# Two transformer layers with attention, gated feed-forward, pooling and RMS norms

A Trainium2 kernel in raw Bass, and a series of changes to it. Each change is traced through the code, then its result is given.

The Python code builds one in-order list of instructions per engine (`PE`, `SCA`, `VEC`, `POOL`, `SP`), and `play` issues each list inside one block with semaphore waits derived from tokens. `Weights` streams fp32 chunks by DMA into three RAW slots and splits each into a high part (SCA) and a low part (VEC) in four WH/WL slots; `mm3` then forms a product from three matmuls. Generators such as `nat_proj`, `rope` and `group_norm` interleave projection, evacuation, attention and normalisation work. The eight PSUM banks are shared by all phases, and `bank_free` holds the tokens of the last evacuation of each. `row_rstd` takes sums over partitions with ONES matmuls, and POOL raises the scaled sums to a power.

## The inputs

The reference program's inputs, by name, type and shape:

~~~text
x: float32 [1, 512, 1024]
norm_mix_pre: float32 [1, 1024]
w_in: float32 [1, 1024, 1536]
q_norm_a: float32 [1, 64]
k_norm_a: float32 [1, 64]
sink_b: float32 [1, 8]
group_norm_a: float32 [1, 512]
group_norm_b: float32 [1, 512]
w_out: float32 [1, 1024, 1024]
norm_mix_post: float32 [1, 1024]
norm_ffn_pre: float32 [1, 1024]
w_gate: float32 [1, 1024, 2816]
w_up: float32 [1, 1024, 2816]
w_down: float32 [1, 2816, 1024]
norm_ffn_post: float32 [1, 1024]
norm1_g_2: float32 [1, 1024]
w_in_2: float32 [1, 1024, 2056]
b_forget_2: float32 [1, 8]
w_pool_2: float32 [1, 4, 128, 128]
pool_scale_2: float32 [1, 512]
w_out_2: float32 [1, 1024, 1024]
norm2_g_2: float32 [1, 1024]
w_gate_2: float32 [1, 1024, 2816]
w_up_2: float32 [1, 1024, 2816]
w_down_2: float32 [1, 2816, 1024]
final_g_2: float32 [1024]
~~~

## The kernel

This version passes the check below. Parts that the changes do not touch are left out, as marked.

~~~python
from contextlib import ExitStack
import numpy as np
import concourse.bass as bass
from concourse import mybir
ACT = mybir.ActivationFunctionType
ALU = mybir.AluOpType
AX = mybir.AxisListType
F32 = mybir.dt.float32
F32R = mybir.dt.float32r
BF16 = mybir.dt.bfloat16
EPS = 1e-6
NEG = -3.0e38
D = 1024
FF = 2816
NF = FF // 128
BASE = 16640
NRAW = 3
NSPLIT = 4
WCOLS = 1056
G_PRE, G_POST, G_FPRE, G_FPOST, G_N1, G_N2, G_A, G_B, G_PS = 0, 8, 16, 24, 32, 40, 48, 52, 56
NG = 60
class Signal:
    def __init__(self, handle):
        self.handle, self.value, self.owner = handle, 0, None
    def up(self, owner, by):
        assert self.owner in (None, owner)
        self.owner = owner
        self.value += by
        return (self, self.value)
class Queue:
    def __init__(self, name):
        self.name, self.ops, self.seen = name, [], {}
    def __call__(self, fn, *waits, sig=None, by=1):
        need = []
        todo = list(waits)
        while todo:
            w = todo.pop()
# ... lines 38 to 48 left out
    def play(self, engine):
        for need, fn, sig, by in self.ops:
            best = {}
            for s, v in need:
                best[s] = max(best.get(s, 0), v)
            for s, v in best.items():
                engine.wait_ge(s.handle, v)
            ins = fn(engine)
            if sig is not None:
                ins.then_inc(sig.handle, by)
# ... lines 59 to 85 left out
def program(nc, x, norm_mix_pre, w_in, q_norm_a, k_norm_a, sink_b, group_norm_a, group_norm_b, w_out,
# ... lines 87 to 91 left out
    def sg(name):
        if name not in signals:
            signals[name] = Signal(ctx.enter_context(nc.semaphore(name)))
        return signals[name]
    PE, SCA, VEC, POOL, SP = (Queue(n) for n in ("pe", "act", "dve", "pool", "sp"))
    def sb(name, shape, dt, off):
        return nc.alloc_sbuf_tensor_at(name, shape, dt, offset=BASE + off)
    o_xt, o_hh, o_hl = 0, 16384, 32768
    XT = sb("XT", [128, 8, 512], F32, o_xt)
    HH = sb("HH", [128, 8, 512], F32R, o_hh)
    HL = sb("HL", [128, 8, 512], F32R, o_hl)
    o_raw = 49152
    RAW = [sb(f"RAW{i}", [128, WCOLS], F32, o_raw + 4224 * i) for i in range(NRAW)]
    o_w = o_raw + 4224 * NRAW
    WH = [sb(f"WH{i}", [128, WCOLS], F32R, o_w + 8448 * i) for i in range(NSPLIT)]
    WL = [sb(f"WL{i}", [128, WCOLS], F32R, o_w + 8448 * i + 4224) for i in range(NSPLIT)]
    o_c = o_w + 8448 * NSPLIT
    cur = [o_c]
    def const(name, shape, dt, nbytes):
        t = sb(name, shape, dt, cur[0])
        cur[0] += (nbytes + 31) // 32 * 32
        return t
    IDENT = const("IDENT", [128, 128], F32, 512)
    ONES = const("ONES", [128, 128], F32, 512)
    UPPER = const("UPPER", [128, 128], F32, 512)
    IDB = const("IDB", [128, 128], BF16, 256)
    MLB = const("MLB", [128, 128], BF16, 256)
    MRB = const("MRB", [128, 128], BF16, 256)
    ONB = const("ONB", [128, 128], BF16, 256)
    GC = const("GC", [128, NG], F32, 240)
    ICNT = const("ICNT", [128, 4, 16], F32, 256)
    SEL = const("SEL", [128, 8], F32R, 32)
    SKB = const("SKB", [128, 8], BF16, 16)
    BF = const("BF", [128, 8], F32, 32)
    HALF = const("HALF", [128, 1], F32, 4)
    RN = const("RN", [128, 4], F32, 16)
    RN8 = const("RN8", [128, 4], F32, 16)
    RT = const("RT", [128, 4], F32, 16)
    SST = const("SST", [128, 4], F32, 16)
    SSH = const("SSH", [128, 16], F32, 64)
    FH16 = const("FH16", [128, 16], F32, 64)
    NM = const("NM", [128, 8], F32, 32)
    DEN = const("DEN", [128, 8], F32, 32)
    RD = const("RD", [128, 8], F32, 32)
    RSC = const("RSC", [128, 12, 8], F32, 384)
    SKF = const("SKF", [128, 8], F32, 32)
    SKT = const("SKT", [128, 8], F32, 32)
    o_r = cur[0]
    REG = 229368 - BASE - o_r
    def rg(name, shape, dt, off):
        t = sb(name, shape, dt, o_r + off)
        n = 4 if dt != BF16 else 2
        for s in shape[1:]:
            n *= s
        assert off + n <= REG, (name, off + n, REG)
        return t
    XN = rg("XN", [128, 4, 1024], F32, 0)
    PTH = [rg(f"PTH{i}", [128, 4, 256], F32R, 8192 * i) for i in range(2)]
    PTL = [rg(f"PTL{i}", [128, 4, 256], F32R, 8192 * i + 4096) for i in range(2)]
    MIX1 = rg("MIX1", [128, 8, 512], F32, 0)
    OR = rg("OR", [128, 8, 512], F32, 16384)
    QS = rg("QS", [128, 8, 512], F32R, 32768)
    K1 = rg("K1", [128, 4, 512], F32R, 49152)
    K2 = rg("K2", [128, 2, 512], F32R, 57344)
    VS = rg("VS", [128, 4, 4, 128], F32R, 61440)
    PR = [rg(f"PR{i}", [128, 516], F32, 69632 + 2080 * i) for i in range(4)]
    OT = [rg(f"OT{i}", [128, 256], F32, 77952 + 1024 * i) for i in range(2)]
    TQ1 = rg("TQ1", [128, 4, 64], F32, 80000)
    TQ2 = rg("TQ2", [128, 4, 64], F32, 81024)
    TAB = rg("TAB", [128, 4, 4, 64], F32, 82048)
    RW = [rg(f"RW{i}", [128, 512], F32, 86144 + 2048 * i) for i in range(2)]
    QRAW = rg("QRAW", [128, 4, 256], F32, 90240)
    WA = rg("WA", [128, 4, 256], F32, 94336)
    WB = rg("WB", [128, 4, 256], F32, 98432)
    KLN = rg("KLN", [128, 4, 256], F32R, 98432)
    STK = rg("STK", [128, 4, 4, 128], F32R, 102528)
    SQ4 = rg("SQ4", [128, 4, 512], F32, 102528)
    GV = rg("GV", [64, 128], F32, 102528)
    CSM = rg("CSM", [128, 456], F32, 104576)
    QKG = rg("QKG", [128, 2, 64], F32, 106496)
    TS = [rg(f"TS{i}", [128, 512], F32, 2048 * i) for i in range(2)]
    TU = [rg(f"TU{i}", [128, 512], F32, 4096 + 2048 * i) for i in range(2)]
    FFH = rg("FFH", [128, NF, 512], F32R, 8192)
    FFL = rg("FFL", [128, NF, 512], F32R, 8192 + 2048 * NF)
    o_n = 8192 + 4096 * NF
    NSQ = [rg(f"NSQ{i}", [128, 512], F32, o_n + 2048 * i) for i in range(2)]
    NSUM = rg("NSUM", [128, 512], F32, o_n + 4096)
    NRP = rg("NRP", [128, 512], F32, o_n + 6144)
    NU = [rg(f"NU{i}", [128, 256], F32, o_n + 8192 + 1024 * i) for i in range(2)]
    NSUM2 = rg("NSUM2", [128, 512], F32, o_n + 10240)
    R2 = rg("R2", [128, 512], F32, o_n + 12288)
    MIX2 = sb("MIX2", [128, 8, 512], F32, o_hl)
    QS2 = rg("QS2", [128, 8, 512], F32R, 16384)
    K1B = rg("K1B", [128, 8, 512], F32R, 32768)
    K2B = rg("K2B", [128, 4, 512], F32R, 49152)
    VSB = rg("VSB", [128, 8, 4, 128], F32R, 57344)
    PRB = [rg(f"PRB{i}", [128, 512], F32, 73728 + 2048 * i) for i in range(4)]
    OTB = [rg(f"OTB{i}", [128, 256], F32, 81920 + 1024 * i) for i in range(2)]
    FLG, FL1, FL2, FL3 = (rg(f"FLG{i}", [128, 4, 8], F32, 81920 + 128 * i) for i in range(4))
    CN = rg("CN", [128, 4, 16], F32R, 82432)
    ORB = rg("ORB", [128, 4, 512], F32, 83968)
    CT = rg("CT", [16, 512], F32R, 92160)
    STK2 = rg("STK2", [128, 4, 4, 128], F32R, 94208)
    KLN2 = rg("KLN2", [128, 4, 256], F32R, 102400)
    AH = [rg(f"AH{i}", [128, 512], F32R, 94208 + 4096 * i if i < 3 else 73728) for i in range(4)]
    AL = [rg(f"AL{i}", [128, 512], F32R, 94208 + 4096 * i + 2048 if i < 3 else 75776) for i in range(4)]
    UR = rg("UR", [128, 4, 512], F32, 16384)
    _pl = [32768, 36864, 49152, 83968]
    PLH = [rg(f"PLH{i}", [128, 512], F32R, _pl[i]) for i in range(4)]
    PLL = [rg(f"PLL{i}", [128, 512], F32R, _pl[i] + 2048) for i in range(4)]
    PS1 = rg("PS1", [128, 512], F32, 57344)
    PS2 = rg("PS2", [128, 512], F32, 59392)
    PDH = rg("PDH", [128, 512], F32R, 61440)
    PDL = rg("PDL", [128, 512], F32R, 63488)
    X3N = sb("X3N", [128, 4, 1024], F32, o_hh)
    YO = sb("YO", [128, 4, 1024], F32, o_hl)
    FG = rg("FG", [128, 1024], F32, o_n)
    JNK = rg("JNK", [128, 512], F32, o_n + 4096)
    SSF = rg("SSF", [128, 8], F32, o_n + 6144)
    SSG = rg("SSG", [128, 4], F32, o_n + 6176)
    RFN = rg("RFN", [128, 4], F32, o_n + 6208)
    B = [ctx.enter_context(nc.psum_tensor(f"B{i}", [128, 512], F32)) for i in range(8)]
    bank_free = [[] for _ in range(8)]
    def f32(ap):
        return ap.bitcast(F32)
    chunks = []
    def wchunk(w, k0, nk, c0, nc_):
        chunks.append(([(w[0, 128 * k0:128 * (k0 + nk), c0:c0 + nc_].rearrange("(k p) c -> p k c", p=128), 0, nc_)],
                       nk, nc_))
    def wchunk2(w, k0, nk, ca, cb):
        chunks.append(([(w[0, 128 * k0:128 * (k0 + nk), c:c + 128].rearrange("(k p) c -> p k c", p=128), 128 * i, 128)
                        for i, c in enumerate((ca, cb))], nk, 256))
# ... lines 224 to 234 left out
    def ffn_chunks(wg, wu, interleave):
        for p in range(NF // 2):
            order = [(w, kh) for kh in range(2) for w in (wg, wu)] if p == 0 and interleave else \
                [(w, kh) for w in (wg, wu) for kh in range(2)]
            for w, kh in order:
                wchunk(w, 4 * kh, 4, 256 * p, 256)
    ffn_chunks(w_gate, w_up, True)
    KD = [(k, min(4, NF - k)) for k in range(0, NF, 4)]
# ... lines 243 to 262 left out
        def __init__(self):
            self.loaded, self.split_n, self.next = 0, 0, 0
            self.dma, self.hi, self.lo, self.free = {}, {}, {}, {}
        def view(self, t, j):
            _, nk, n = chunks[j]
            return t[:, :nk * n].rearrange("p (k c) -> p k c", k=nk)
        def load(self):
            j = self.loaded
            if j >= len(chunks) or (j >= NRAW and j - NRAW >= self.split_n):
                return False
            pieces, nk, n = chunks[j]
            dst = self.view(RAW[j % NRAW], j)
            raw_free = [self.hi[j - NRAW], self.lo[j - NRAW]] if j >= NRAW else None
            for ap, c0, cn in pieces:
                self.dma[j] = SP(lambda e, ap=ap, c0=c0, cn=cn: e.dma_start(dst[:, :, c0:c0 + cn], ap),
                                 raw_free, sig=sg(f"dma_w{j % NRAW}"), by=16)
            self.loaded += 1
            return True
        def split(self):
            j = self.split_n
            if j >= self.loaded or (j >= NSPLIT and (j - NSPLIT) not in self.free):
                return False
            _, nk, n = chunks[j]
            raw, hi, lo = (t[:, :nk * n] for t in (RAW[j % NRAW], WH[j % NSPLIT], WL[j % NSPLIT]))
            slot_free = self.free.get(j - NSPLIT)
            self.hi[j] = SCA(lambda e: e.activation(hi, raw, ACT.Copy), self.dma[j], slot_free, sig=sg("act_w"))
            self.lo[j] = VEC(lambda e: e.tensor_tensor(lo, raw, f32(hi), ALU.subtract), self.hi[j], slot_free,
                             sig=sg("dve_w"))
            self.split_n += 1
            return True
        def ahead(self, n):
            while self.loaded < min(n, len(chunks)) and self.load():
                pass
            while self.split_n < min(n, len(chunks)):
                if not self.split():
                    break
                self.load()
            while self.load():
                pass
        def take(self):
            j = self.next
            self.next += 1
            self.ahead(j + 1)
            self.ahead(j + 3)
            assert self.split_n > j
            return j, self.view(WH[j % NSPLIT], j), self.view(WL[j % NSPLIT], j), [self.hi[j], self.lo[j]]
    W = Weights()
    def mm3(dst, sta, mov, start, stop, *waits, sig=None):
        (sh, sl), (mh, ml) = sta, mov
        PE(lambda e: e.matmul(dst, sh, mh, start=start, stop=False), *waits)
        PE(lambda e: e.matmul(dst, sh, ml, start=False, stop=False))
        return PE(lambda e: e.matmul(dst, sl, mh, start=False, stop=stop), sig=sig)
    def transpose(dst, src, *waits, sig=None):
        n = src.shape[0]
        return PE(lambda e: e.transpose(dst, src, IDENT[0:n, 0:n]), *waits, sig=sig)
    gv_rows = [(G_PRE, norm_mix_pre, 8), (G_POST, norm_mix_post, 8), (G_FPRE, norm_ffn_pre, 8),
               (G_FPOST, norm_ffn_post, 8), (G_N1, norm1_g_2, 8), (G_N2, norm2_g_2, 8),
# ... lines 320 to 345 left out
    ones_ready = POOL(lambda e: e.memset(SKB[:, :], 0.0), sig=cst)
    def half_col(shape):
        return HALF[:, 0:1].to_broadcast(shape)
    gv_t = transpose(B[5][:, 0:NG], GV[0:NG, :], ld_gv, ld_ident, sig=sg("pe_misc"))
    gains = VEC(lambda e: e.tensor_copy(GC[:, :], B[5][:, 0:NG]), gv_t, sig=sg("dve_misc"))
    bank_free[5] = [gains]
    def gcol(g, k):
        return GC[:, g + k:g + k + 1]
# ... lines 354 to 357 left out
    for kt in range(8):
# ... lines 359 to 384 left out
        if kt == 5:
# ... lines 386 to 414 left out
            for s in range(2):
                a, z = 32 * s, 32 * (1 - s)
                tk = VEC(lambda e, a=a, z=z: e.tensor_tensor(
                    TAB[:, 1, :, a:a + 32], TAB[:, 1, :, a:a + 32],
                    QKG[:, 1:2, z:z + 32].to_broadcast([128, 4, 32]), ALU.mult), tq, sig=sg("dve_tab"))
    def nat_rstd(ss_tok):
        a = VEC(lambda e: e.tensor_scalar(RT[:, :], SST[:, :], 1.0 / D, EPS, ALU.mult, ALU.add), ss_tok,
                sig=sg("dve_rn"))
        p = POOL(lambda e: e.tensor_tensor(RN[:, :], RT[:, :], half_col([128, 4]), ALU.pow), a, ones_ready,
                 sig=sg("pool_rn"))
        q = VEC(lambda e: e.tensor_scalar(RN8[:, :], RN[:, :], 0.125, None, ALU.mult), p, sig=sg("dve_rn"))
        return [p, q]
    ss_tok = None
    for b in range(4):
        ss_tok = SCA(lambda e, b=b: e.activation(WA[:, :, :].rearrange("p a c -> p (a c)"), XN[:, b, :], ACT.Square,
                                                 accum_out=SST[:, b:b + 1]), ld_x, ss_tok, sig=sg("act_ss"))
    rn = nat_rstd(ss_tok)
    xn_free = ss_tok
    kv_free = [kv_done]
    t_ring = [2, 3]
    t_count = [0]
    def t_bank():
        bk = t_ring[t_count[0] % 2]
        t_count[0] += 1
        return bk
    class Bag:
        pass
    A = Bag()
    A.q_ready, A.k_ready, A.v_ready = {}, None, None
    A.qraw_free = A.wb_free = A.stk_free = None
    A.qs_free = {}
    def v_evac(banks, vs, r, h0, nh, step, done, waits):
        for bk in sorted({bk for bk, _ in banks}):
            mine = [(b, B[bk][:, off:off + 64 * nh].rearrange("p (h c) -> p h c", c=64))
                    for b, (bank, off) in enumerate(banks) if bank == bk]
            for b, src in mine:
                hi = SCA(lambda e, src=src, b=b: e.activation(vs[:, h0:h0 + nh, b, 0:64], src, ACT.Copy,
                                                              scale=r[:, b:b + 1]), done, waits, sig=sg("act_v"))
            for b, src in mine:
                tok = VEC(lambda e, src=src, b=b: e.scalar_tensor_tensor(
                    vs[:, h0:h0 + nh, b, 64:128], src, r[:, b:b + 1], f32(vs[:, h0:h0 + nh, b, 0:64]),
                    ALU.mult, ALU.subtract), hi, waits, sig=sg("dve_v"))
            bank_free[bk] = [tok]
        return tok
    def rope(kind, banks, done, slot):
        n_a = {"qa": 4, "qb": 0, "k": 2}[kind]
        scale = RN8 if kind == "qb" else RN
        ev = []
        for b in range(4):
            bk, off = banks[b]
            ev.append(SCA(lambda e, bk=bk, off=off, b=b: e.activation(
                QRAW[:, b, :], B[bk][:, off:off + 256], ACT.Copy, scale=scale[:, b:b + 1]),
                done, rn, A.qraw_free, sig=sg("act_q")))
        for b in range(4):
            bank_free[banks[b][0]] = [ev[b]]
        src_t = ev[3]
        yield
# ... lines 472 to 557 left out
        else:
            for i in range(4):
                A.q_ready[slot + i] = done_t
    def nat_proj(banks, hs, res):
        for kh in range(2):
            j, wh, wl, wt = W.take()
# ... lines 564 to 576 left out
    PJ = [(6, 0), (6, 256), (7, 0), (7, 256)]
    def q_group(kind, slot):
        res = []
        yield from nat_proj(PJ, h_ready, res)
        yield from rope(kind, PJ, res[0], slot)
    def drain(gen):
        for _ in gen:
            pass
    KB = [(0, 0), (0, 256), (1, 0), (1, 256)]
    VB = [(2, 0), (2, 256), (3, 0), (3, 256)]
    A.v_ready = v_evac(VB, VS, RN, 0, 4, None, [kv_done], rn)
    A.wb_free = ss_tok
    A.stk_free = [consts, gains]
    kgen = rope("k", KB, [kv_done], 0)
    next(kgen)
    proj0 = q_group("qa", 0)
    for _ in range(17):
        next(proj0)
        next(kgen, None)
    drain(kgen)
    proj1 = q_group("qa", 4)
    steps = 0
    for _ in range(14):
# ... lines 600 to 602 left out
    class Attention:
        LT = 2
        def __init__(self, units, P, OTs, vs):
            self.units, self.P, self.OTs, self.vs = units, P, OTs, vs
            self.npair = 0
        def scores(self, i):
            u = self.units[i]
            u.bank = i % 2
            n = u.n
            dst = B[u.bank]
            w = [bank_free[u.bank], u.ready()]
            PE(lambda e: e.matmul(dst[:, 0:n], u.q, u.k1, start=True, stop=False), w)
            last = not u.extra
            u.s = PE(lambda e: e.matmul(dst[:, 0:n], u.qh, u.k2, start=False, stop=last),
# ... lines 617 to 621 left out
        def maxes(self, i):
            u = self.units[i]
            c = i % 8
            u.max = VEC(lambda e: e.tensor_reduce(NM[:, c:c + 1], B[u.bank][:, 0:u.width], AX.X, ALU.max, negate=True),
                        u.s, self.units[i - 8].exp if i >= 8 else None, sig=sg("dve_max"))
        def exps(self, i):
            u = self.units[i]
            c = i % 8
            p = self.P[i % 4]
            u.exp = SCA(lambda e: e.activation(p[:, 0:u.width], B[u.bank][:, 0:u.width], ACT.Exp, bias=NM[:, c:c + 1],
                                               scale=1.0, accum_out=DEN[:, c:c + 1]),
                        u.max, self.units[i - 4].t if i >= 4 else u.p_free,
                        self.units[i - 8].rec if i >= 8 else None, sig=sg("act_exp"))
            bank_free[u.bank] = [u.exp]
        def norms(self, i):
            u = self.units[i]
            c = i % 8
            p = self.P[i % 4]
            u.rec = VEC(lambda e: e.reciprocal(RD[:, c:c + 1], DEN[:, c:c + 1]), u.exp,
                        self.units[i - 8].norm if i >= 8 else None, sig=sg("dve_rec"))
            u.norm = POOL(lambda e: e.tensor_scalar(p[:, 0:u.n], p[:, 0:u.n], RD[:, c:c + 1], 1.0, ALU.mult, ALU.mult),
                          u.rec, u.exp, sig=sg("pool_p"))
# ... lines 644 to 660 left out
        def values(self, i):
# ... lines 662 to 667 left out
            kbs = sorted(set(range(u0.kb, u0.kb + u0.n // 128)) | set(range(u1.kb, u1.kb + u1.n // 128)))
            def cols(kb):
                has = [u.kb <= kb < u.kb + u.n // 128 for u in (u0, u1)]
                return (0 if has[0] else 128, 256 if has[1] else 128)
# ... lines 672 to 689 left out
        def run(self, fill):
            self.pv_tok, self.ot_free = {}, {}
            n = len(self.units)
            LT = self.LT
# ... lines 694 to 709 left out
    class Unit:
        pass
    def make_units(first, q_of, kv_of, b_keys, extra, o_of, vrd, done, pair0=0, p_free=None, pt_free=None):
        pass
    def filler(gens):
        live = list(gens)
        def go(n):
            while n > 0 and live:
                try:
                    next(live[0])
                    n -= 1
                except StopIteration:
                    live.pop(0)
        return go
    units = []
    o_done = {}
    for h in range(16):
        win = h >= 8
        kv = (h // 4)
        for b in range(4):
# ... lines 730 to 734 left out
            u.kb, u.n = k0, 128 * (k1 - k0)
            u.width = u.n + 1 if win else u.n
            slot = h % 8
            u.q = QS[:, slot, 128 * b:128 * b + 128]
# ... lines 739 to 748 left out
                if b < 3:
                    u.extra.append((u.n - 128, 128, IDB[:, :], MRB[:, :], [consts]))
                u.extra.append((u.n, 1, ONB[0:65, :], SKB[0:65, h - 8:h - 7], [sink_ready, s4]))
            u.o = OR[64 * (h % 2):64 * (h % 2) + 64, h // 2, 256 * (b // 2):256 * (b // 2) + 256]
            u.done = lambda t, h=h: o_done.__setitem__(h, t)
            units.append(u)
    rstd_use = [0]
    def row_rstd(dst, sums, n, bank, done, dst_free):
        nb = sums.shape[1] // 128
        i = rstd_use[0]
        rstd_use[0] += 1
        v, r = RSC[:, i, 0:nb], RSC[:, i, 4:4 + nb]
        for b in range(nb):
            m = PE(lambda e, b=b: e.matmul(B[bank][:, b:b + 1], sums[:, 128 * b:128 * b + 128], ONES[:, 0:1],
                                           start=True, stop=True), done, ones_ready, bank_free[bank],
                   sig=sg("pe_misc") if b == nb - 1 else None)
        a = VEC(lambda e: e.tensor_scalar(v, B[bank][:, 0:nb], 1.0 / n, EPS, ALU.mult, ALU.add), m, sig=sg("dve_row"))
        p = POOL(lambda e: e.tensor_tensor(r, v, half_col([128, nb]), ALU.pow), a, sig=sg("pool_row"))
        for b in range(nb):
            m = PE(lambda e, b=b: e.matmul(B[bank][:, 128 * b:128 * b + 128], r[:, b:b + 1].to_broadcast([128, 128]),
                                           IDENT[:, :], start=True, stop=True), p,
                   sig=sg("pe_misc") if b == nb - 1 else None)
        c = VEC(lambda e: e.tensor_copy(dst, B[bank][:, 0:128 * nb]), m, dst_free, sig=sg("dve_row"))
        bank_free[bank] = [c]
        return c
    hs_o = [None] * 8
    def group_norm(g, col, bank, h_free):
        src = OR[:, 4 * g:4 * g + 4, :]
        ow = [o_done[8 * g + i] for i in range(8)]
        sq = SCA(lambda e: e.activation(SQ4[:, :, :], src, ACT.Square), ow, A.stk_free, A.sq4_free, sig=sg("act_gn"))
        yield
        s = VEC(lambda e: e.tensor_tensor(SQ4[:, 0:2, :], SQ4[:, 0:2, :], SQ4[:, 2:4, :], ALU.add), sq, sig=sg("dve_gn"))
        yield
        s = VEC(lambda e: e.tensor_tensor(RW[0][:, :], SQ4[:, 0, :], SQ4[:, 1, :], ALU.add), s, A.rw_free, sig=sg("dve_gn"))
        A.sq4_free = s
        yield
        p = row_rstd(RW[1][:, :], RW[0][:, :], 512, bank, s, A.rw_free)
        yield
        for i in range(4):
            t = 4 * g + i
            n = VEC(lambda e, t=t: e.tensor_tensor(OR[:, t, :], OR[:, t, :], RW[1][:, :], ALU.mult), p, sig=sg("dve_gn"))
            hi = SCA(lambda e, t=t, i=i: e.activation(HH[:, t, :], OR[:, t, :], ACT.Copy, scale=gcol(col, i)), n, h_free,
                     sig=sg("act_gn"))
            hs_o[t] = VEC(lambda e, t=t, i=i: e.scalar_tensor_tensor(HL[:, t, :], OR[:, t, :], gcol(col, i),
                                                                     f32(HH[:, t, :]), ALU.mult, ALU.subtract),
                          hi, h_free, n, sig=sg("dve_gn"))
            yield
        A.rw_free = n
    A.sq4_free = A.rw_free = None
    proj4 = q_group("qb", 8)
    proj5 = q_group("qb", 12)
    def late_a():
        A.h_free = (signals["pe_proj"], signals["pe_proj"].value)
        yield from group_norm(0, G_A, 6, A.h_free)
    def spread(plan):
        given = [0] * len(plan)
        def go(i):
            for p, (gen, s0, s1, n) in enumerate(plan):
                if s0 <= i < s1:
                    want = -(-n * (i + 1 - s0) // (s1 - s0))
                    while given[p] < want:
                        given[p] += 1
                        next(gen, None)
                if i == s1 - 1:
                    drain(gen)
        return go
# ... lines 815 to 817 left out
            def done_q(i=i):
                A.qs_free[units[i].h] = units[i].s
# ... lines 820 to 823 left out
    def scores_and_release(i):
        scores0(i)
        if units[i].q_done:
            units[i].q_done()
# ... lines 828 to 830 left out
    pv_end = att.pv_tok[units[-1].pair]
    def tr_mm(dst, chunk, k, m, h, kt, cols, start, stop, *waits, sig=None):
        j, wh, wl, wt = chunk
        hh, hl = h
        return mm3(dst, (wh[:, k, 128 * m:128 * m + 128], wl[:, k, 128 * m:128 * m + 128]),
                   (hh[:, kt, cols], hl[:, kt, cols]), start, stop, wt, *waits, sig=sig)
    ALLC = slice(0, 512)
    HALVES = [slice(0, 256), slice(256, 512)]
    class PostNorm:
        def __init__(self, mix, g_post, g_next, mix_free, work_free, rp_bank, r_bank, nat, h_free):
            self.mix, self.gp, self.gn = mix, g_post, g_next
            self.mix_free, self.work_free = mix_free, work_free
            self.rp_bank, self.r_bank, self.nat, self.h_free = rp_bank, r_bank, nat, h_free
            self.nsq, self.sum_tok = [work_free, work_free], [None, None]
            self.count = 0
            self.mix_tok = {}
            self.h = [[None, None] for _ in range(8)]
            self.u_tok = [work_free, work_free]
            self.first = True
            self.sums2 = [None, None]
        def full(self, m, bank, done):
            c = SCA(lambda e: e.activation(self.mix[:, m, :], B[bank][:, :], ACT.Copy), done, self.mix_free,
                    sig=sg("act_mix"))
            bank_free[bank] = [c]
            self.mix_tok[m] = [c, c]
            i = self.count % 2
            self.count += 1
            if self.first:
                t = SCA(lambda e: e.activation(NSUM[:, :], self.mix[:, m, :], ACT.Square), c, self.work_free,
                        sig=sg("act_msq"))
                self.sum_tok = [t, t]
                self.first = False
                return
            q = SCA(lambda e: e.activation(NSQ[i][:, :], self.mix[:, m, :], ACT.Square), c, self.nsq[i],
                    sig=sg("act_msq"))
            t = VEC(lambda e: e.tensor_tensor(NSUM[:, :], NSUM[:, :], NSQ[i][:, :], ALU.add), q, self.sum_tok,
                    sig=sg("dve_msum"))
            self.nsq[i] = t
            self.sum_tok = [t, t]
        def half(self, hf, bank, done):
            cols = HALVES[hf]
            i = self.count % 2
            self.count += 1
            q = SCA(lambda e: e.activation(NSQ[i][:, :], B[bank][:, :], ACT.Square), done, self.nsq[i], sig=sg("act_msq"))
            t = VEC(lambda e: e.tensor_tensor(NSUM[:, cols], NSUM[:, cols], NSQ[i][:, 0:256], ALU.add), q,
                    self.sum_tok[hf], sig=sg("dve_msum"))
            t = VEC(lambda e: e.tensor_tensor(NSUM[:, cols], NSUM[:, cols], NSQ[i][:, 256:512], ALU.add), t,
                    sig=sg("dve_msum"))
            self.nsq[i] = t
            self.sum_tok[hf] = t
            c = SCA(lambda e: e.activation(self.mix[:, 6:8, cols], B[bank][:, :].rearrange("p (m c) -> p m c", m=2),
                                           ACT.Copy), q, sig=sg("act_mix"))
            bank_free[bank] = [c]
            for m in (6, 7):
                self.mix_tok.setdefault(m, [None, None])[hf] = c
            rb = self.rp_bank[hf]
            p = row_rstd(NRP[:, cols], NSUM[:, cols], D, rb, t, self.work_free)
            pend = None
            sums = None
            for kt in range(8):
                n = kt % 2
                u = VEC(lambda e, kt=kt, n=n: e.scalar_tensor_tensor(
                    NU[n][:, :], self.mix[:, kt, cols], gcol(self.gp, kt), NRP[:, cols], ALU.mult, ALU.mult),
                    p, self.mix_tok[kt][hf], self.u_tok[n], sig=sg("dve_x"))
                xx = VEC(lambda e, kt=kt, n=n: e.tensor_tensor(XT[:, kt, cols], XT[:, kt, cols], NU[n][:, :], ALU.add),
                         u, sig=sg("dve_x"))
                self.u_tok[n] = xx
                if pend:
                    pend()
                hi = SCA(lambda e, kt=kt: e.activation(HH[:, kt, cols], XT[:, kt, cols], ACT.Copy,
                                                       scale=gcol(self.gn, kt)), xx, self.h_free[hf], sig=sg("act_h"))
                def lo(kt=kt, hi=hi, xx=xx):
                    self.h[kt][hf] = VEC(lambda e: e.scalar_tensor_tensor(
                        HL[:, kt, cols], XT[:, kt, cols], gcol(self.gn, kt), f32(HH[:, kt, cols]), ALU.mult,
                        ALU.subtract), hi, xx, self.h_free[hf], sig=sg("dve_h"))
                pend = lo
                if kt == 0:
                    sums = SCA(lambda e: e.activation(NSUM2[:, cols], XT[:, 0, cols], ACT.Square), xx, self.work_free,
                               sig=sg("act_xsq"))
                else:
                    z = kt % 2
                    q = SCA(lambda e, kt=kt, z=z: e.activation(NSQ[z][:, 0:256], XT[:, kt, cols], ACT.Square), xx,
                            self.nsq[z], sig=sg("act_xsq"))
                    sums = POOL(lambda e, z=z: e.tensor_tensor(NSUM2[:, cols], NSUM2[:, cols], NSQ[z][:, 0:256], ALU.add),
                                q, sums, sig=sg("pool_xsum"))
                    self.nsq[z] = sums
            pend()
            self.sums2[hf] = sums
    def row_norm2(pn, bank):
        return row_rstd(R2[:, :], NSUM2[:, :], D, bank, pn.sums2, None)
    OH = (HH, HL)
    mpb = {0: (6, 7), 1: (0, 1), 2: (2, 3)}
    gb = group_norm(1, G_B, 4, A.h_free)
    drain(gb)
    bank_w = {}
    for kh in range(2):
# ... lines 927 to 936 left out
    wo_b = None
    post1 = PostNorm(MIX1, G_POST, G_FPRE, [pv_end], [signals["dve_gn"].value and (signals["dve_gn"], signals["dve_gn"].value),
                     A.stk_free], (6, 7), None, False, [None, None])
    def tail_halves(pn, groups, hsrc, hready, banks, head, first_done):
        outs = []
        for hf in range(2):
# ... lines 943 to 962 left out
    tail_halves(post1, [(ch_a, 0, 4), (ch_b, 4, 4)], OH, hs_o, (4, 5),
                lambda hf, t: post1.half(hf, (4, 5)[hf], t), None)
    def glu(fi, n, cols, pg, pu, r, done, free, it):
        ts, tu = TS[it % 2], TU[it % 2]
        width = cols.stop - cols.start
# ... lines 968 to 980 left out
    F = Bag()
# ... lines 982 to 1047 left out
    def h1(kt, hf):
        return post1.h[kt] if hf is None else post1.h[kt][hf]
# ... lines 1050 to 1052 left out
    FS = (FFH, FFL)
# ... lines 1054 to 1086 left out
    def h2(kt, hf):
        return post2.h[kt] if hf is None else post2.h[kt][hf]
    qk0 = [W.take() for _ in range(4)]
    qk_t = {}
    for hf in range(2):
        for c, ch in enumerate(qk0):
            j, wh, wl, wt = ch
            kh, which = c // 2, c % 2
            for k in range(4):
                kt = 4 * kh + k
                for bb in range(2):
                    b = 2 * hf + bb
                    bk = (4 + which) if hf == 0 else (6 + which)
                    tok = slice(128 * b, 128 * b + 128)
                    t = mm3(B[bk][:, 256 * bb:256 * bb + 256], (HH[:, kt, tok], HL[:, kt, tok]),
                            (wh[:, k, :], wl[:, k, :]), kt == 0 and bb == 0, kt == 7 and bb == 1, wt, h2(kt, hf),
                            bank_free[bk] if kt == 0 else None, sig=sg("pe_proj") if (k == 3 and bb == 1) else None)
            if hf == 1:
                W.free[j] = t
            qk_t[hf, which] = t
    r2 = row_norm2(post2, 0)
    use2 = rstd_use[0] - 1
    rn2 = VEC(lambda e: e.tensor_copy(RN[:, :], RSC[:, use2, 4:8]), r2, rn, sig=sg("dve_rn"))
    rn2 = VEC(lambda e: e.tensor_scalar(RN8[:, :], RN[:, :], 0.125, None, ALU.mult), rn2, sig=sg("dve_rn"))
    chain_end = [r2, (signals["dve_x"], signals["dve_x"].value), (signals["dve_h"], signals["dve_h"].value)]
    A2 = Bag()
    A2.q_ready, A2.k_ready, A2.v_ready = {}, {}, {}
    A2.stk_free = chain_end
    A2.kln_free = chain_end
    def q2_evac(banks, done, h0):
        st = STK2[:, :, :, :].rearrange("p b (h s) c -> p b h s c", s=2)
        for bk in sorted({bk for bk, _ in banks}):
            mine = [(b, s, B[bk][:, off:off + 256].rearrange("p (h s c) -> p h s c", s=2, c=64)[:, :, s, :])
                    for b, (bank, off) in enumerate(banks) if bank == bk for s in range(2)]
            for b, s, src in mine:
                hi = SCA(lambda e, b=b, s=s, src=src: e.activation(
                    st[:, b, :, s, 64 * s:64 * s + 64], src, ACT.Copy, scale=RN8[:, b:b + 1]),
                    done, rn2, A2.stk_free, sig=sg("act_q"))
            yield
            for b, s, src in mine:
                lo = VEC(lambda e, b=b, s=s, src=src: e.scalar_tensor_tensor(
                    st[:, b, :, s, 64 - 64 * s:128 - 64 * s], src, RN8[:, b:b + 1],
                    f32(st[:, b, :, s, 64 * s:64 * s + 64]), ALU.mult, ALU.subtract), hi, A2.stk_free, rn2,
                    sig=sg("dve_q"))
            bank_free[bk] = [lo]
            yield
        evs = []
        for b in range(4):
            bk = t_bank()
            for h in range(4):
                tr = transpose(B[bk][:, 128 * h:128 * h + 128], f32(STK2[:, b, h, :]), lo, bank_free[bk],
                               sig=sg("pe_tq") if h == 3 else None)
            ev = SCA(lambda e, bk=bk, b=b: e.activation(QS2[:, h0:h0 + 4, 128 * b:128 * b + 128],
                                                      B[bk][:, :].rearrange("p (h c) -> p h c", h=4), ACT.Copy),
                     tr, f_end, sig=sg("act_qs"))
            bank_free[bk] = [ev]
            evs.append(ev)
            yield
        A2.stk_free = tr
        for h in range(4):
            A2.q_ready[h0 + h] = evs
    def k2_evac(banks, done, h0):
        for bk in sorted({bk for bk, _ in banks}):
            mine = [(b, B[bk][:, off:off + 256].rearrange("p (h c) -> p h c", c=64))
                    for b, (bank, off) in enumerate(banks) if bank == bk]
            for b, src in mine:
                for s in range(2):
                    hi = SCA(lambda e, b=b, s=s, src=src: e.activation(
                        STK2[:, b, :, 64 * s:64 * s + 64], src, ACT.Copy, scale=RN[:, b:b + 1]),
                        done, rn2, A2.stk_free, sig=sg("act_q"))
            yield
            for b, src in mine:
                lo = VEC(lambda e, b=b, src=src: e.scalar_tensor_tensor(
                    KLN2[:, b, :].rearrange("p (h c) -> p h c", c=64), src, RN[:, b:b + 1], f32(STK2[:, b, :, 0:64]),
                    ALU.mult, ALU.subtract), hi, A2.kln_free, rn2, sig=sg("dve_q"))
            bank_free[bk] = [lo]
            yield
        evs = []
        for b in range(4):
            bk = t_bank()
            for h in range(4):
                tr = transpose(B[bk][:, 128 * h:128 * h + 128], f32(STK2[:, b, h, :]), lo, bank_free[bk],
                               sig=sg("pe_tq") if h == 3 else None)
            ev = SCA(lambda e, bk=bk, b=b: e.activation(K1B[:, h0:h0 + 4, 128 * b:128 * b + 128],
                                                      B[bk][:, :].rearrange("p (h c) -> p h c", h=4), ACT.Copy),
                     tr, f_end, sig=sg("act_qs"))
            bank_free[bk] = [ev]
            yield
            bk = t_bank()
            for h in range(2):
                tr = transpose(B[bk][:, 128 * h:128 * h + 128], f32(KLN2[:, b, 128 * h:128 * h + 128]), bank_free[bk],
                               sig=sg("pe_tq") if h == 1 else None)
            ev = SCA(lambda e, bk=bk, b=b: e.activation(K2B[:, h0 // 2:h0 // 2 + 2, 128 * b:128 * b + 128],
                                                      B[bk][:, 0:256].rearrange("p (h c) -> p h c", h=2), ACT.Copy),
                     tr, f_end, sig=sg("act_qs"))
            bank_free[bk] = [ev]
            evs.append(ev)
            yield
        A2.stk_free = A2.kln_free = tr
        for h in range(4):
            A2.k_ready[h0 + h] = evs
# ... lines 1188 to 1192 left out
    VA = [(0, 0), (0, 256), (1, 0), (1, 256)]
    VBK = [(4, 0), (5, 0), (6, 0), (7, 0)]
# ... lines 1195 to 1213 left out
    def v(fn, *w):
        return VEC(fn, *w, sig=sg("dve_f"))
# ... lines 1216 to 1236 left out
    def qk1():
        res = []
        yield from nat_proj(PJ, h2r, res)
        yield from q2_evac(PJ, res, 4)
        res = []
        yield from nat_proj(PJ, h2r, res)
        yield from k2_evac(PJ, res, 4)
# ... lines 1244 to 1266 left out
    def o_split(i):
        src = ORB[:, i, :]
        w = [o2_done[2 * i], o2_done[2 * i + 1], A2.stk_free, A2.kln_free]
        if i == 3:
            w.append(units2[-1].t)
        hi = SCA(lambda e: e.activation(AH[i][:, :], src, ACT.Copy), w, sig=sg("act_os"))
        mix_ready[i] = VEC(lambda e: e.tensor_tensor(AL[i][:, :], src, f32(AH[i][:, :]), ALU.subtract), hi, w,
                           sig=sg("dve_os"))
# ... lines 1275 to 1366 left out
    def wo2(mp, kh, first):
        ch = W.take()
        j, wh, wl, wt = ch
        for k in range(4):
            kt = 4 * kh + k
            for m in range(2):
                bk = mpb2[mp][m]
                t = mm3(B[bk][:, :], (wh[:, k, 128 * m:128 * m + 128], wl[:, k, 128 * m:128 * m + 128]),
                        (mh[kt][:, :], ml[kt][:, :]), first and k == 0, (not first) and k == 3, wt, mix_ready[kt],
                        bank_free[bk] if first and k == 0 else None, sig=sg("pe_wo") if k == 3 else None)
        W.free[j] = t
        return t
    def res2(m, bank, done):
        x3[m] = VEC(lambda e: e.tensor_tensor(XT[:, m, :], B[bank][:, :], XT[:, m, :], ALU.add), done, sig=sg("dve_x3"))
        bank_free[bank] = [x3[m]]
# ... lines 1382 to 1424 left out
    sqf = {}
    def finish(b, q, bank, done):
        cols = slice(512 * q, 512 * q + 512)
        x4[b, q] = VEC(lambda e: e.tensor_tensor(X3N[:, b, cols], B[bank][:, :], X3N[:, b, cols], ALU.add), done, x3n,
                       sig=sg("dve_x4"))
        bank_free[bank] = [x4[b, q]]
        sqf[b, q] = SCA(lambda e: e.activation(JNK[:, :], X3N[:, b, cols], ACT.Square,
                                               accum_out=SSF[:, 2 * b + q:2 * b + q + 1]), x4[b, q], sqf.get("last"),
                        ld_fg, sig=sg("act_sf"))
        sqf["last"] = sqf[b, q]
    dsets = [(0, 1, 2, 3), (4, 5, 6, 7)]
    nchunk = NF // 2
    HOLD = 4
# ... lines 1438 to 1472 left out
    for c in hold:
        W.free[c[0]] = t
    SP(lambda e: e.wait_ge(signals["dma_out"].handle, 64))
    assert W.next == len(chunks)
    with nc.Block() as block:
        @block.sync
        def _(e):
            SP.play(e)
        @block.scalar
        def _(e):
            SCA.play(e)
        @block.vector
        def _(e):
            VEC.play(e)
        @block.gpsimd
        def _(e):
            POOL.play(e)
        @block.tensor
        def _(e):
            PE.play(e)
_INS = ["x", "norm_mix_pre", "w_in", "q_norm_a", "k_norm_a", "sink_b", "group_norm_a", "group_norm_b", "w_out",
# ... lines 1494 to 1496 left out
def kernel(**inputs):
# ... lines 1498 to 1502 left out
    for name in _INS + list(consts):
        a = consts[name] if name in consts else np.ascontiguousarray(inputs[name])
        arrays[f"in_{name}_dram"] = a
        args.append(nc.dram_tensor(f"in_{name}_dram", a.shape, mybir.dt.from_np(a.dtype), kind="ExternalInput").ap())
    args.append(nc.dram_tensor("out_0_dram", (1, 512, 1024), F32, kind="ExternalOutput").ap())
# ... lines 1508 to 1511 left out
~~~

## The check

Each version is built for the chip and then run in the instruction-level simulator with its race detector on. The run must end, and the outputs must be finite and agree with the reference within bounds. A version can fail by a data race (a PSUM bank conflict among them), a semaphore race, a deadlock, NaN or inf, wrong values, a read of memory that it has not written, or a refusal by the build. The simulator fills memory that was never written with NaN and refuses most reads of bytes that still belong to an earlier tile.

## Change 1, to the kernel above

~~~diff
--- before.py
+++ after.py
@@ -1105,10 +1105,14 @@
                 W.free[j] = t
             qk_t[hf, which] = t
     r2 = row_norm2(post2, 0)
-    use2 = rstd_use[0] - 1
-    rn2 = VEC(lambda e: e.tensor_copy(RN[:, :], RSC[:, use2, 4:8]), r2, rn, sig=sg("dve_rn"))
-    rn2 = VEC(lambda e: e.tensor_scalar(RN8[:, :], RN[:, :], 0.125, None, ALU.mult), rn2, sig=sg("dve_rn"))
-    chain_end = [r2, (signals["dve_x"], signals["dve_x"].value), (signals["dve_h"], signals["dve_h"].value)]
+    for b in range(4):
+        ss = PE(lambda e, b=b: e.matmul(B[1][:, 2 * b:2 * b + 2], NSUM2[:, 128 * b:128 * b + 128], ONES[:, 0:2],
+                                        start=True, stop=True), bank_free[1], post2.sums2, sig=sg("pe_misc"))
+    sst = VEC(lambda e: e.tensor_copy(SST[:, :], B[1][:, 0:8].rearrange("p (b t) -> p b t", t=2)[:, :, 0]), ss, rn,
+              sig=sg("dve_rn"))
+    bank_free[1] = [sst]
+    rn2 = nat_rstd(sst)
+    chain_end = [r2, (signals["dve_x"], signals["dve_x"].value), (signals["dve_h"], signals["dve_h"].value), sst]
     A2 = Bag()
     A2.q_ready, A2.k_ready, A2.v_ready = {}, {}, {}
     A2.stk_free = chain_end
~~~

The change replaces the copy of the reciprocal roots from RSC into RN with four two-column matmuls of NSUM2 into B[1], a copy into SST, and a call of nat_rstd. Two things are to be checked: whether B[1] is free for these matmuls and holds all four row sums when SST is filled, and whether every earlier reader of RN, RN8, RT and SST has finished before they are rewritten.

Each of the four matmuls carries `bank_free[1]`, the token of bank 1's last evacuation, and `post2.sums2`, one token per 256-token half, so all of NSUM2 is final. Matmul b writes columns 2b and 2b+1, eight columns of one bank. Each has `start=True`; the Trainium skill's page "PSUM — Partial Sum Buffer" states that this clears written-bits, not data, and that matmuls complete in program order. The earlier columns therefore keep their sums, `ss` covers all four matmuls, and `sst` reads columns 0, 2, 4 and 6.

`sst` also waits on `rn`, whose POOL token follows the VEC read of SST and belongs to the reader of RT. Inside `nat_rstd`, `a` waits on `sst`, `p` on `a` and `q` on `p`.

The values scaled by RN and RN8 feed attention. `o_done` gates `group_norm`, whose `hs_o` leads to the PostNorm sums and XT, and NSUM2 is squared from XT. `post2.sums2` thus follows those readers, and RN and RN8 are rewritten only after `sst`.

Verdict: it passes the check.

Result: the version passed the check.

## Change 2, on top of change 1

~~~diff
--- before.py
+++ after.py
@@ -133,7 +133,11 @@
     NM = const("NM", [128, 8], F32, 32)
     DEN = const("DEN", [128, 8], F32, 32)
     RD = const("RD", [128, 8], F32, 32)
-    RSC = const("RSC", [128, 12, 8], F32, 384)
+    FLG = const("FLG", [128, 4, 8], F32, 128)
+    FL1 = const("FL1", [128, 4, 8], F32, 128)
+    FL2 = const("FL2", [128, 4, 8], F32, 128)
+    FL3 = const("FL3", [128, 4, 8], F32, 128)
+    CN = const("CN", [128, 4, 16], F32R, 256)
     SKF = const("SKF", [128, 8], F32, 32)
     SKT = const("SKT", [128, 8], F32, 32)
     o_r = cur[0]
@@ -187,8 +191,6 @@
     VSB = rg("VSB", [128, 8, 4, 128], F32R, 57344)
     PRB = [rg(f"PRB{i}", [128, 512], F32, 73728 + 2048 * i) for i in range(4)]
     OTB = [rg(f"OTB{i}", [128, 256], F32, 81920 + 1024 * i) for i in range(2)]
-    FLG, FL1, FL2, FL3 = (rg(f"FLG{i}", [128, 4, 8], F32, 81920 + 128 * i) for i in range(4))
-    CN = rg("CN", [128, 4, 16], F32R, 82432)
     ORB = rg("ORB", [128, 4, 512], F32, 83968)
     CT = rg("CT", [16, 512], F32R, 92160)
     STK2 = rg("STK2", [128, 4, 4, 128], F32R, 94208)
@@ -752,25 +754,10 @@
             u.o = OR[64 * (h % 2):64 * (h % 2) + 64, h // 2, 256 * (b // 2):256 * (b // 2) + 256]
             u.done = lambda t, h=h: o_done.__setitem__(h, t)
             units.append(u)
-    rstd_use = [0]
-    def row_rstd(dst, sums, n, bank, done, dst_free):
-        nb = sums.shape[1] // 128
-        i = rstd_use[0]
-        rstd_use[0] += 1
-        v, r = RSC[:, i, 0:nb], RSC[:, i, 4:4 + nb]
-        for b in range(nb):
-            m = PE(lambda e, b=b: e.matmul(B[bank][:, b:b + 1], sums[:, 128 * b:128 * b + 128], ONES[:, 0:1],
-                                           start=True, stop=True), done, ones_ready, bank_free[bank],
-                   sig=sg("pe_misc") if b == nb - 1 else None)
-        a = VEC(lambda e: e.tensor_scalar(v, B[bank][:, 0:nb], 1.0 / n, EPS, ALU.mult, ALU.add), m, sig=sg("dve_row"))
-        p = POOL(lambda e: e.tensor_tensor(r, v, half_col([128, nb]), ALU.pow), a, sig=sg("pool_row"))
-        for b in range(nb):
-            m = PE(lambda e, b=b: e.matmul(B[bank][:, 128 * b:128 * b + 128], r[:, b:b + 1].to_broadcast([128, 128]),
-                                           IDENT[:, :], start=True, stop=True), p,
-                   sig=sg("pe_misc") if b == nb - 1 else None)
-        c = VEC(lambda e: e.tensor_copy(dst, B[bank][:, 0:128 * nb]), m, dst_free, sig=sg("dve_row"))
-        bank_free[bank] = [c]
-        return c
+    def row_rstd(dst, src_psum, n, width, done, tmp, tag):
+        a = VEC(lambda e: e.tensor_scalar(tmp, src_psum, 1.0 / n, EPS, ALU.mult, ALU.add), done, sig=sg("dve_row"))
+        p = POOL(lambda e: e.tensor_tensor(dst, tmp, half_col([128, width]), ALU.pow), a, sig=sg("pool_row"))
+        return a, p
     hs_o = [None] * 8
     def group_norm(g, col, bank, h_free):
         src = OR[:, 4 * g:4 * g + 4, :]
@@ -782,7 +769,11 @@
         s = VEC(lambda e: e.tensor_tensor(RW[0][:, :], SQ4[:, 0, :], SQ4[:, 1, :], ALU.add), s, A.rw_free, sig=sg("dve_gn"))
         A.sq4_free = s
         yield
-        p = row_rstd(RW[1][:, :], RW[0][:, :], 512, bank, s, A.rw_free)
+        m = PE(lambda e: e.matmul(B[bank][:, :], ONES[:, :], RW[0][:, :], start=True, stop=True), s, ones_ready,
+               bank_free[bank], sig=sg("pe_misc"))
+        yield
+        a, p = row_rstd(RW[1][:, :], B[bank][:, :], 512, 512, m, RW[0][:, :], "g")
+        bank_free[bank] = [a]
         yield
         for i in range(4):
             t = 4 * g + i
@@ -847,7 +838,6 @@
             self.h = [[None, None] for _ in range(8)]
             self.u_tok = [work_free, work_free]
             self.first = True
-            self.sums2 = [None, None]
         def full(self, m, bank, done):
             c = SCA(lambda e: e.activation(self.mix[:, m, :], B[bank][:, :], ACT.Copy), done, self.mix_free,
                     sig=sg("act_mix"))
@@ -884,7 +874,10 @@
             for m in (6, 7):
                 self.mix_tok.setdefault(m, [None, None])[hf] = c
             rb = self.rp_bank[hf]
-            p = row_rstd(NRP[:, cols], NSUM[:, cols], D, rb, t, self.work_free)
+            m = PE(lambda e: e.matmul(B[rb][:, 0:256], ONES[:, :], NSUM[:, cols], start=True, stop=True), t,
+                   bank_free[rb], sig=sg("pe_misc"))
+            a, p = row_rstd(NRP[:, cols], B[rb][:, 0:256], D, 256, [m, self.work_free], NRP[:, cols], "p")
+            bank_free[rb] = [a]
             pend = None
             sums = None
             for kt in range(8):
@@ -908,16 +901,24 @@
                     sums = SCA(lambda e: e.activation(NSUM2[:, cols], XT[:, 0, cols], ACT.Square), xx, self.work_free,
                                sig=sg("act_xsq"))
                 else:
-                    z = kt % 2
-                    q = SCA(lambda e, kt=kt, z=z: e.activation(NSQ[z][:, 0:256], XT[:, kt, cols], ACT.Square), xx,
-                            self.nsq[z], sig=sg("act_xsq"))
-                    sums = POOL(lambda e, z=z: e.tensor_tensor(NSUM2[:, cols], NSUM2[:, cols], NSQ[z][:, 0:256], ALU.add),
+                    i = kt % 2
+                    q = SCA(lambda e, kt=kt, i=i: e.activation(NSQ[i][:, 0:256], XT[:, kt, cols], ACT.Square), xx,
+                            self.nsq[i], sig=sg("act_xsq"))
+                    sums = POOL(lambda e, i=i: e.tensor_tensor(NSUM2[:, cols], NSUM2[:, cols], NSQ[i][:, 0:256], ALU.add),
                                 q, sums, sig=sg("pool_xsum"))
-                    self.nsq[z] = sums
+                    self.nsq[i] = sums
             pend()
-            self.sums2[hf] = sums
+            self.sums2 = getattr_sums(self, hf, sums)
+    def getattr_sums(obj, hf, tok):
+        d = obj.__dict__.setdefault("sums2", [None, None])
+        d[hf] = tok
+        return d
     def row_norm2(pn, bank):
-        return row_rstd(R2[:, :], NSUM2[:, :], D, bank, pn.sums2, None)
+        m = PE(lambda e: e.matmul(B[bank][:, :], ONES[:, :], NSUM2[:, :], start=True, stop=True), pn.sums2,
+               bank_free[bank], sig=sg("pe_misc"))
+        a, p = row_rstd(R2[:, :], B[bank][:, :], D, 512, m, R2[:, :], "2")
+        bank_free[bank] = [a]
+        return p
     OH = (HH, HL)
     mpb = {0: (6, 7), 1: (0, 1), 2: (2, 3)}
     gb = group_norm(1, G_B, 4, A.h_free)
~~~

The change makes row_rstd work in place on row sums that a full ONES matmul broadcasts into PSUM, and replaces RSC with FLG to FL3 and CN in the constant area. Two things are to be checked: whether every rg tile still ends within REG after the constants grow, and whether RW[0], NRP and R2 are overwritten only after their last readers and read only after the POOL power.

`R2` ends highest, at 98304 + 12288 + 2048 = 112640. The constants lose 384 bytes and gain 4 × 128 + 256 = 768, so `o_r` moves from 99616 to 100000 and `REG` is 229368 - 16640 - 100000 = 112728. The assertion in `rg` holds with 88 bytes left.

In `row_rstd`, `a` waits on `m` and `p` waits on `a`. RW[0]'s last reader is `m` itself. NRP and R2 are raised in place, and `u` reads NRP after `p`. These orders hold.

The renamed loop variable decides. `half` sets `i = self.count % 2`, and its first lambda writes `NSQ[i]` without binding `i`. `play` calls that lambda after the build, when the kt loop has left `i` at 7 % 2 = 1. `half` sets `mix_tok` for tiles 6 and 7 only, so `full` ran for six tiles and the first `half` has count 6: its wait came from `self.nsq[0]`, count 4's VEC add. The SCA square writes NSQ[1] instead, unordered with count 5's add, which reads NSQ[1] into NSUM.

Verdict: it fails with a data race.

Result: the version failed with a data race.

~~~text
RaceCondition: Single-core race (core 0)
WRITE(NSQ1_130) without proper synchronization with prior op READ(NSQ1_130) which is DVE instruction #350, but this WRITE is only synchronized with DVE instructions through #349.
Prior Instruction I-3373 : DVE TensorTensor wait:S[act_msq]>=6 out=[dt.float32@NSUM_131_set:[[512, 128], [1, 512]]] in=[dt.float32@NSUM_131_set:[[512, 128], [1, 512]], dt.float32@NSQ1_130_set:[[512, 128], [1, 512]]] op=AluOpType.add  update:S[dve_msum]++1
Current Instruction I-1381 : ACT Activation wait:S[pe_wo]>=14 out=[dt.float32@NSQ1_130_set:[[512, 128], [1, 512]]] in=[dt.float32@B4_set:[[512, 128], [1, 512]], 0, 1, 0] func=ActivationFunctionType.Square  update:S[act_msq]++1
~~~

## Change 3, to the kernel above

~~~diff
--- before.py
+++ after.py
@@ -1115,19 +1115,18 @@
     A2.kln_free = chain_end
     def q2_evac(banks, done, h0):
         st = STK2[:, :, :, :].rearrange("p b (h s) c -> p b h s c", s=2)
-        for bk in sorted({bk for bk, _ in banks}):
-            mine = [(b, s, B[bk][:, off:off + 256].rearrange("p (h s c) -> p h s c", s=2, c=64)[:, :, s, :])
-                    for b, (bank, off) in enumerate(banks) if bank == bk for s in range(2)]
-            for b, s, src in mine:
-                hi = SCA(lambda e, b=b, s=s, src=src: e.activation(
-                    st[:, b, :, s, 64 * s:64 * s + 64], src, ACT.Copy, scale=RN8[:, b:b + 1]),
+        lo = None
+        for b in range(4):
+            bk, off = banks[b]
+            src = B[bk][:, off:off + 256].rearrange("p (h s c) -> p h s c", s=2, c=64)
+            for s in range(2):
+                oh, ol = 64 * s, 64 * (1 - s)
+                hi = SCA(lambda e, b=b, s=s, oh=oh, src=src: e.activation(
+                    st[:, b, :, s, oh:oh + 64], src[:, :, s, :], ACT.Copy, scale=RN8[:, b:b + 1]),
                     done, rn2, A2.stk_free, sig=sg("act_q"))
-            yield
-            for b, s, src in mine:
-                lo = VEC(lambda e, b=b, s=s, src=src: e.scalar_tensor_tensor(
-                    st[:, b, :, s, 64 - 64 * s:128 - 64 * s], src, RN8[:, b:b + 1],
-                    f32(st[:, b, :, s, 64 * s:64 * s + 64]), ALU.mult, ALU.subtract), hi, A2.stk_free, rn2,
-                    sig=sg("dve_q"))
+                lo = VEC(lambda e, b=b, s=s, oh=oh, ol=ol, src=src: e.scalar_tensor_tensor(
+                    st[:, b, :, s, ol:ol + 64], src[:, :, s, :], RN8[:, b:b + 1], f32(st[:, b, :, s, oh:oh + 64]),
+                    ALU.mult, ALU.subtract), hi, A2.stk_free, rn2, sig=sg("dve_q"))
             bank_free[bk] = [lo]
             yield
         evs = []
@@ -1146,19 +1145,17 @@
         for h in range(4):
             A2.q_ready[h0 + h] = evs
     def k2_evac(banks, done, h0):
-        for bk in sorted({bk for bk, _ in banks}):
-            mine = [(b, B[bk][:, off:off + 256].rearrange("p (h c) -> p h c", c=64))
-                    for b, (bank, off) in enumerate(banks) if bank == bk]
-            for b, src in mine:
-                for s in range(2):
-                    hi = SCA(lambda e, b=b, s=s, src=src: e.activation(
-                        STK2[:, b, :, 64 * s:64 * s + 64], src, ACT.Copy, scale=RN[:, b:b + 1]),
-                        done, rn2, A2.stk_free, sig=sg("act_q"))
-            yield
-            for b, src in mine:
-                lo = VEC(lambda e, b=b, src=src: e.scalar_tensor_tensor(
-                    KLN2[:, b, :].rearrange("p (h c) -> p h c", c=64), src, RN[:, b:b + 1], f32(STK2[:, b, :, 0:64]),
-                    ALU.mult, ALU.subtract), hi, A2.kln_free, rn2, sig=sg("dve_q"))
+        lo = None
+        for b in range(4):
+            bk, off = banks[b]
+            src = B[bk][:, off:off + 256].rearrange("p (h c) -> p h c", c=64)
+            for s in range(2):
+                hi = SCA(lambda e, b=b, s=s, src=src: e.activation(STK2[:, b, :, 64 * s:64 * s + 64], src, ACT.Copy,
+                                                                  scale=RN[:, b:b + 1]),
+                         done, rn2, A2.stk_free, sig=sg("act_q"))
+            lo = VEC(lambda e, b=b, src=src: e.scalar_tensor_tensor(
+                KLN2[:, b, :].rearrange("p (h c) -> p h c", c=64), src, RN[:, b:b + 1], f32(STK2[:, b, :, 0:64]),
+                ALU.mult, ALU.subtract), hi, A2.kln_free, rn2, sig=sg("dve_q"))
             bank_free[bk] = [lo]
             yield
         evs = []
~~~

The change reorders q2_evac and k2_evac to go block by block, issuing each block's SCA and VEC work together instead of all SCA work on a bank before the VEC work. Two things are to be checked: whether SCA and VEC never access the same PSUM bank at the same time, and whether bank_free, set after each block, never releases a bank whose other block is still unread.

The qk0 loop puts two blocks into bank 4 at columns `256 * bb`, and PJ puts two into each of banks 6 and 7. In the new `q2_evac` the SCA queue holds four reads of one bank, for (b, s) = (0, 0), (0, 1), (1, 0), (1, 1). They wait on `done`, `rn2` and `A2.stk_free`, and none of these names a VEC instruction of this loop. Of these four, the VEC read for (0, 0) waits on the `hi` of (0, 0) alone, with three SCA reads of bank 4 still to come.

After that one `act_q` increment VEC reads bank 4 while SCA reads it too. The Trainium skill's page on PSUM counts a ScalarE read against a VectorE read in one bank and quadrant as a collision, disjoint columns included. `k2_evac` has the same gap between block 0's `lo` and block 1's SCA reads.

`bank_free[bk]` ends as the second block's `lo`, whose `dve_q` value counts the earlier ones, and `qk1` builds its next `nat_proj` after `q2_evac` ends. That release holds; the reads of bank 4 collide.

Verdict: it fails with a data race.

Result: the version failed with a data race.

~~~text
PsumBankConflict: PSUM bank conflict (core 0): DVE READ(B4) and the earlier Activation READ(B4) both use PSUM bank 4, partitions 0-31, and nothing orders them: the earlier instruction is Activation instruction #490 and engine DVE is only synchronized with Activation instructions through #487. Two engines may not access one 2048-byte PSUM bank within the same 32-partition quadrant at the same time, reads included and whether or not their bytes overlap (here partitions 0-127 on Activation and 0-127 on DVE): the bank is one single-ported RAM per partition and the hardware does not arbitrate. On trn2 the NEFF runs to completion and NRT reports TRAINIUM_NC_ERROR_TYPE_PSUM_COLLISION (NRT_EXEC_COMPLETED_WITH_ERR, code 1004), a colliding read can return corrupted data and a colliding Activation or DVE write is mostly dropped; measured for every pairing of a PE write, an Activation read or write and a DVE read or write in one block, clean across quadrants and across banks. Order the two with a semaphore wait, or put them on different banks. (neuron-cc's scheduler fences such pairs, in a pass concourse does not run; Tile serializes the accesses to each PSUM bank.)
[cut]
~~~

## Change 4, to the kernel above

~~~diff
--- before.py
+++ after.py
@@ -444,16 +444,15 @@
     A.qraw_free = A.wb_free = A.stk_free = None
     A.qs_free = {}
     def v_evac(banks, vs, r, h0, nh, step, done, waits):
-        for bk in sorted({bk for bk, _ in banks}):
-            mine = [(b, B[bk][:, off:off + 64 * nh].rearrange("p (h c) -> p h c", c=64))
-                    for b, (bank, off) in enumerate(banks) if bank == bk]
-            for b, src in mine:
-                hi = SCA(lambda e, src=src, b=b: e.activation(vs[:, h0:h0 + nh, b, 0:64], src, ACT.Copy,
-                                                              scale=r[:, b:b + 1]), done, waits, sig=sg("act_v"))
-            for b, src in mine:
-                tok = VEC(lambda e, src=src, b=b: e.scalar_tensor_tensor(
-                    vs[:, h0:h0 + nh, b, 64:128], src, r[:, b:b + 1], f32(vs[:, h0:h0 + nh, b, 0:64]),
-                    ALU.mult, ALU.subtract), hi, waits, sig=sg("dve_v"))
+        tok = None
+        for b in range(4):
+            bk, off = banks[b]
+            src = B[bk][:, off:off + 64 * nh].rearrange("p (h c) -> p h c", c=64)
+            hi = SCA(lambda e, src=src, b=b: e.activation(vs[:, h0:h0 + nh, b, 0:64], src, ACT.Copy,
+                                                          scale=r[:, b:b + 1]), done, waits, sig=sg("act_v"))
+            tok = VEC(lambda e, src=src, b=b: e.scalar_tensor_tensor(
+                vs[:, h0:h0 + nh, b, 64:128], src, r[:, b:b + 1], f32(vs[:, h0:h0 + nh, b, 0:64]),
+                ALU.mult, ALU.subtract), hi, waits, sig=sg("dve_v"))
             bank_free[bk] = [tok]
         return tok
     def rope(kind, banks, done, slot):
@@ -590,7 +589,7 @@
     kgen = rope("k", KB, [kv_done], 0)
     next(kgen)
     proj0 = q_group("qa", 0)
-    for _ in range(17):
+    for _ in range(16):
         next(proj0)
         next(kgen, None)
     drain(kgen)
~~~

The change makes v_evac issue its SCA and VEC instructions block by block instead of bank by bank, and steps proj0 16 times instead of 17 before drain(kgen). Two things are to be checked: whether SCA and VEC never access the same PSUM bank at the same time in v_evac, and whether proj0's evacuation of banks 6 and 7 is ordered before proj1's matmuls into them.

`VB` is `[(2, 0), (2, 256), (3, 0), (3, 256)]`, and with nh = 4 each block spans 256 columns, so blocks 0 and 1 share bank 2. The SCA copy of every block waits on `done` and `waits`, here `[kv_done]` and `rn`, and neither names a VEC instruction of `v_evac`. SCA therefore goes from block 0 to block 1 without regard to VEC. The VEC `tok` of block 0 waits on block 0's `hi`, one `act_v` increment before block 1's.

Once that increment lands, VEC reads columns 0 to 255 of bank 2 while SCA reads columns 256 to 511. The Trainium skill's page on PSUM says that a bank cannot serve two engines in the same quadrant at once, reads and disjoint columns included. The accesses race on bank 2, and blocks 2 and 3 repeat the pattern on bank 3.

For banks 6 and 7, `bank_free` takes proj0's tokens in `rope` just before its first `yield`, so the step count can govern what proj1 sees. The call of `v_evac` stands before `proj0 = q_group("qa", 0)`, so the conflict on bank 2 comes first.

Verdict: it fails with a data race.

Result: the version failed with a data race.

~~~text
PsumBankConflict: PSUM bank conflict (core 0): DVE READ(B2) and the earlier Activation READ(B2) both use PSUM bank 2, partitions 0-31, and nothing orders them: the earlier instruction is Activation instruction #35 and engine DVE is only synchronized with Activation instructions through #34. Two engines may not access one 2048-byte PSUM bank within the same 32-partition quadrant at the same time, reads included and whether or not their bytes overlap (here partitions 0-127 on Activation and 0-127 on DVE): the bank is one single-ported RAM per partition and the hardware does not arbitrate. On trn2 the NEFF runs to completion and NRT reports TRAINIUM_NC_ERROR_TYPE_PSUM_COLLISION (NRT_EXEC_COMPLETED_WITH_ERR, code 1004), a colliding read can return corrupted data and a colliding Activation or DVE write is mostly dropped; measured for every pairing of a PE write, an Activation read or write and a DVE read or write in one block, clean across quadrants and across banks. Order the two with a semaphore wait, or put them on different banks. (neuron-cc's scheduler fences such pairs, in a pass concourse does not run; Tile serializes the accesses to each PSUM bank.)
[cut]
~~~
